# A change to a kernel

A Trainium2 kernel in Tile. Each change is traced through the code before it is run; then its result is given, and at the end why.

## The inputs

From the reference program:

~~~python
D_MODEL = 1024
BATCH = 1
SEQ = 256
DEPTH = 1
HEAD_DIM = 64
ROPE_DIM = HEAD_DIM // 4
ROPE_THETA = 500000.0
DIFF_HEADS = 4
DIFF_V_DIM = 2 * HEAD_DIM
NSA_HEADS = 8
NSA_KV_HEADS = 2
NSA_GROUP = NSA_HEADS // NSA_KV_HEADS
N_BRANCH = 3
CMP_BLOCK = 32
CMP_STRIDE = 16
CMP_HIDDEN = 4 * HEAD_DIM
SEL_BLOCK = 64
SEL_TOP_N = 16
WINDOW = 512
D_FF = 2816
Q_BLOCK = 128
SEL_Q_CHUNK = 64
MIX_WIDTH = DIFF_HEADS * DIFF_V_DIM + NSA_HEADS * HEAD_DIM
IN_SIZES = (DIFF_HEADS * 2 * HEAD_DIM, DIFF_HEADS * 2 * HEAD_DIM, DIFF_HEADS * DIFF_V_DIM,
            NSA_HEADS * HEAD_DIM) + (NSA_KV_HEADS * HEAD_DIM,) * 6 + (NSA_HEADS * N_BRANCH,)
IN_WIDTH = sum(IN_SIZES)
EPS = 1e-6
NEG_INF = -1e30
FORCE_SCORE = 1e9
DEPTH_2 = 2
ATTN_HEADS = 16
ATTN_KV_HEADS = 4
ATTN_GROUP = ATTN_HEADS // ATTN_KV_HEADS
ATTN_HEAD_DIM = 64
ATTN_Q_DIM = ATTN_HEADS * ATTN_HEAD_DIM
ATTN_KV_DIM = ATTN_KV_HEADS * ATTN_HEAD_DIM
ATTN_IN_DIM = ATTN_Q_DIM + 2 * ATTN_KV_DIM
WINDOW_2 = 128
def setup_inputs(seed=0):
    out = dict(first_inputs(seed))
    for name, value in second_inputs(seed + 1).items():
        if name != "x":
            out[name + "_2"] = value
    return out
def setup_inputs(seed=0):
    import zlib
    import numpy as np
    out = dict(_drawn_inputs(seed))
    spreads = {}
    factors = {'lambda_k1': 8.0,
     'lambda_q2': 8.0,
     'cmp_pe_k': 8.0,
     'attn_q_gain_2': 7.648,
     'attn_k_gain_2': 8.0,
     'gdn_norm_2': 3.486,
     'ffn_conv_b_2': 5.572,
     'attn_sinks_2': 8.0}
    for name, (base, spread) in spreads.items():
        noise = np.random.default_rng([zlib.crc32(name.encode()), seed]).standard_normal(out[name].shape)
        drawn = base * np.exp(spread * noise) if base else spread * noise
        out[name] = jnp.asarray(drawn.astype(out[name].dtype))
    for name, factor in factors.items():
        out[name] = (out[name] * factor).astype(out[name].dtype)
    return out
~~~

## The kernel

This version passes the check below. Parts that the changes do not touch are left out, as marked.

~~~python
import numpy as np
from contextlib import ExitStack, nullcontext
import concourse.bass as bass
import concourse.tile as tile
from concourse import mybir
from concourse._compat import with_exitstack
F32 = mybir.dt.float32
BF16 = mybir.dt.bfloat16
F32R = mybir.dt.float32r
I32 = mybir.dt.int32
AF = mybir.ActivationFunctionType
OP = mybir.AluOpType
AX = mybir.AxisListType
PSUM = bass.MemoryType.PSUM
DRAM = bass.MemoryType.DRAM
LAG = 5
NRAW = 3
NBIG = 12
U = 1.3
LEAD = 8
ALT = 'tr', 'lin', 'xn'
CMP = 15.0, 3.0, 0.8
W2K = dict(ws=(4, 4), wp=(2, 2), wt=(2, 1), wa=(2, 1))
NORM = 8.0
EPS = 1e-6
HALVES = slice(0, 64), slice(64, 128)
DEC = "c0", 2.0
CHAIN = 0.85
FILL = "z1", "v0", "kq1", "oa", "z2", "v1", "z3"
ENG = dict(z1=2, v0=3, oa=3, z2=2, z3=2, v1=3)
PRI = dict()
MP = 0, 1
MAGIC = 1597463007.0
BIG = 1e30
INV_FREQ = [1.0, 0.1939227432012558, 0.03760603070259094, 0.007292664609849453,
            0.0014142135623842478, 0.00027424818836152554, 5.3182957344688475e-05,
            1.0313385246263351e-05]
def split_bits(v, bits):
    m, e = np.frexp(v)
    hi = np.ldexp(np.round(m * 2.0 ** bits), int(e) - bits)
    return float(hi), v - hi
def host_consts():
    p = np.arange(128)
    cols, at = [], {}
    def put(name, a):
        a = np.asarray(a, np.float32).reshape(128, -1)
        at[name] = (sum(c.shape[1] for c in cols), a.shape[1])
        cols.append(a)
    put("idn", np.eye(128))
    causal = np.where(p[None, :] <= p[:, None], 0.0, -BIG)
    put("mask", np.concatenate([np.zeros((128, 128)), np.where(p[None, :] > p[:, None], 0.0, -BIG), causal], 1))
# ... lines 52 to 65 left out
    for b in (16,):
        s, d = p[:, None], p[None, :]
        m = (s // (2 * b) == d // (2 * b)) & (s // b % 2 == 0) & (d // b % 2 == 1)
        put(f"lv{b}", np.where(m, -1.0, 0.0) + np.eye(128))
    put("tri", (p[:, None] <= p[None, :]))
    y = np.arange(2)[None, :, None]
    s = np.arange(16)[None, None, :]
# ... lines 73 to 75 left out
    put("mb", np.where(p[:, None] // 16 == np.arange(8)[None, :], 0.5, 0.0))
    return np.ascontiguousarray(np.concatenate(cols, 1)), at
class Kern:
    def __init__(self, ctx, tc, ins, at, out):
        self.tc, self.nc, self.i, self.out = tc, tc.nc, ins, out
        nc = self.nc
        def pool(n, b, **k):
            return ctx.enter_context(tc.tile_pool(name=n, bufs=b, **k))
        self.per = pool("per", 1)
        self.raw = pool("raw", NRAW)
        self.wk = pool("wk", 2)
        self.k = self.flip = 0
        self.turns = {}
        self.alt = False
        self.sm = pool("sm", 2)
        self.big = pool("big", NBIG)
        self.ps = pool("ps", 2, space=PSUM)
        self.dr = pool("dr", 1, space=DRAM)
        self.units, self.gains, self.pend = {}, {}, set()
        self.ahead = LAG
        self.turn = 0
        self.x = [self.per.tile([128, 1024], F32, name=f"x{t}") for t in range(2)]
        for t in range(2):
            nc.sync.dma_start(self.x[t], ins["x"][0, t * 128:t * 128 + 128, :])
        cst = self.per.tile([128, ins["consts"].shape[1]], F32, name="cst")
        nc.sync.dma_start(cst, ins["consts"])
        self.c = {n: cst[:, o:o + w] for n, (o, w) in at.items()}
        self.idn = self.c["idn"]
        self.xTh = self.per.tile([128, 8, 256], F32R, name="xTh")
        self.xTl = self.per.tile([128, 8, 256], F32R, name="xTl")
        self.r = [None, None]
        self.junk = self.per.tile([128, 512], BF16, name="junk")
    def slot(self, name, dt=F32):
        t = self.big.tile([128, 2048], dt, name=name, tag="big")
        if name != "u":
            self.nc.gpsimd.memset(t[:, 0:1].bitcast(F32), 0.0)
        return t
    def work(self, tag, *sh):
        k = self.side(tag)
        t = self.wk.tile([128, 512], F32, name=f"{tag}{k}", bufs=W2K[tag][k])
        if not sh:
            return t
        pat = " ".join("abcd"[:len(sh)])
        n = int(np.prod(sh))
        return t[:, :n].rearrange(f"p ({pat}) -> p {pat}", **dict(zip("abcd", sh))) if len(sh) > 1 else t[:, :n]
    def small(self, name, n, bufs=1, dt=F32):
        sh = [128, n] if isinstance(n, int) else [128, *n]
        return self.sm.tile(sh, dt, name=f"{name}_{self.k}", bufs=bufs)
    def mid(self, name, n=1024, bufs=1, dt=F32):
        return self.wk.tile([128, n], dt, name=f"{name}_{self.side(name)}", bufs=bufs)
    def on(self, k, gen):
        while True:
            was, self.k = self.k, k
            r = next(gen, None)
            self.k = was
            if r is None:
                return
            yield r
    def side(self, tag):
        if tag not in ALT or not self.alt:
            return self.k
        self.turns[tag] = self.turns.get(tag, 1) ^ 1
        return self.turns[tag]
    def bank(self, tag, k=None):
        q = self.ps.tile([128, 512], F32, name=f"{tag}{self.side(tag)}", bufs=2)
        return q if k is None else q.rearrange("p (k n) -> p k n", k=k)
    def unit(self, W, k0, nk, c0, ncol, rows=None, shared=False, eng=None):
        key = (W.tensor.name, W.offset, k0, c0)
        if shared:
            self.pend ^= {key}
        if key in self.units:
            return self.units[key]
        nc = self.nc
        n = nk * ncol
        raw = self.raw.tile([128, 1024], F32, name="raw")
        def v(t):
            return t[:, :n].rearrange("p (k c) -> p k c", c=ncol)
        if rows is None:
            nc.sync.dma_start(v(raw), W[k0 * 128:(k0 + nk) * 128, c0:c0 + ncol]
                              .rearrange("(k p) c -> p k c", p=128))
        else:
            for j, r in enumerate(rows):
                nc.sync.dma_start(raw[j * 64:j * 64 + 64, :ncol], W[r:r + 64, c0:c0 + ncol])
        u = self.slot("u", F32R)
        hi, lo = u[:, :1024], u[:, 1024:]
        with self.sooner("u"):
            nc.scalar.copy(hi[:, :n], raw[:, :n])
            (eng or nc.vector.tensor_tensor)(lo[:, :n], raw[:, :n], hi[:, :n], op=OP.subtract)
        self.units[key] = (v(hi), v(lo))
        return self.units[key]
    def sooner(self, what):
        n = PRI.get(what, 0)
        return self.tc.high_priority(n) if n else nullcontext()
    def pick(self, what):
        n = ENG.get(what, 0)
        v, g = self.nc.vector.tensor_tensor, self.nc.gpsimd.tensor_tensor
        def sub(lo, raw, hi, op):
            self.turn += 1
            (g if n and self.turn % n == 0 else v)(lo, raw, hi, op=op)
        return sub
    def gain(self, g):
        key = (g.tensor.name, g.offset)
        if key not in self.gains:
            t = self.wk.tile([128, 1024], F32, name="gb")
            self.nc.sync.dma_start(t, g[None, :].to_broadcast([128, 1024]))
            self.gains[key] = t
        return self.gains[key]
    def bcast_load(self, pool, name, src, n):
        t = pool.tile([128, n], F32, name=name)
        self.nc.sync.dma_start(t, src[None, :].to_broadcast([128, n]))
        return t
    def split(self, hi, lo, src, col=None):
        if col is None:
            self.nc.scalar.copy(hi, src)
            self.nc.vector.tensor_tensor(lo, src, hi, op=OP.subtract)
        else:
            self.nc.scalar.activation(hi, src, AF.Copy, scale=col)
            self.nc.vector.scalar_tensor_tensor(lo, src, col, hi, op0=OP.mult, op1=OP.subtract)
    def mm3(self, out, xh, xl, wh, wl, first, last):
        mm = self.nc.tensor.matmul
        mm(out, xh, wh, start=first, stop=False)
        mm(out, xh, wl, start=False, stop=False)
        mm(out, xl, wh, start=False, stop=last)
    def rsqrt1(self, s, inv, post, keep):
        g = self.nc.gpsimd
        c = post / inv ** 0.5
        y = self.small(keep, 1, 2)
        h, p = (self.small(f"r{n}", 1) for n in "hp")
        g.tensor_scalar(y.bitcast(I32), s.bitcast(I32), -0.5, MAGIC + np.log2(c) * 2.0 ** 23,
                        op0=OP.mult, op1=OP.add)
        g.tensor_scalar(h, s, -0.5 / c ** 2, None, op0=OP.mult)
        for _ in range(3):
            g.tensor_scalar(p, y, y[:, 0:1], h[:, 0:1], op0=OP.mult, op1=OP.mult)
            g.tensor_scalar(y, p, 1.5, y[:, 0:1], op0=OP.add, op1=OP.mult)
        return y
    def rsqrtn(self, ss, inv, eps, keep=None):
        g = self.nc.gpsimd
        n = ss.shape[1]
        a, p = (self.small(f"r{k}{n}", n) for k in "ap")
        y = self.small(keep, n, 2) if keep else self.small(f"ry{n}", n)
# ... lines 216 to 224 left out
    def rsqrtv(self, ss, eps):
        v = self.nc.vector
        a, y, p = (self.small(f"v{k}", ss.shape[1]) for k in "ayp")
        v.tensor_scalar(a, ss, eps, None, op0=OP.add)
        v.tensor_scalar(y.bitcast(I32), a.bitcast(I32), -0.5, MAGIC, op0=OP.mult, op1=OP.add)
        for _ in range(3):
            v.scalar_tensor_tensor(p, y, -0.5, y, op0=OP.mult, op1=OP.mult)
            v.tensor_tensor(p, p, a, op=OP.mult)
            v.scalar_tensor_tensor(y, p, 1.5, y, op0=OP.add, op1=OP.mult)
        return y
    def row_rsqrt(self, src, post=1.0, keep="ry"):
        nc = self.nc
        ss = [self.small(f"ss{h}", 1) for h in range(2)]
        junk = self.junk
        for h in range(2):
            nc.scalar.activation(junk, src[h], AF.Square, accum_out=ss[h])
        s = self.small("ss", 1)
        nc.gpsimd.tensor_scalar(s, ss[0], ss[1][:, 0:1], EPS * 1024.0, op0=OP.add, op1=OP.add)
        return self.rsqrt1(s, 1.0 / 1024.0, post, keep)
    def prenorm(self, t, g, late):
        nc = self.nc
        x, gb = self.x[t], self.gain(g)
# ... lines 247 to 260 left out
    def transposes(self, srcs):
        p, n = srcs[0].shape
        q = self.bank("tr")
        v = q[:n, :len(srcs) * p].rearrange("n (k p) -> n k p", p=p)
        for j, s in enumerate(srcs):
            self.nc.tensor.transpose(v[:, j, :], s, self.idn[:p, :p])
        return v
    def post_norm(self, t, q, g, scale):
        nc = self.nc
        gb = self.gain(g)
        y = self.mid("xn")
        r = self.row_rsqrt(q, scale)
        sl = [slice(0, 512), slice(512, 1024)]
        for h in range(2):
            nc.vector.tensor_tensor(y[:, sl[h]], q[h], gb[:, sl[h]], op=OP.mult)
        for h in range(2):
            nc.vector.scalar_tensor_tensor(self.x[t][:, sl[h]], y[:, sl[h]], r[:, 0:1],
                                           self.x[t][:, sl[h]], op0=OP.mult, op1=OP.add)
    def residual(self, t, q):
        for h in range(2):
            self.residual_half(t, h, q[h])
    def residual_half(self, t, h, q):
        xs = self.x[t][:, h * 512:h * 512 + 512]
        self.nc.vector.tensor_tensor(xs, q, xs, op=OP.add)
    def linA(self, t, W, c0, ncol, evac, eng=None):
        q = self.bank("lin")
        nk = 2 if ncol > 128 else 8
        for k0 in range(0, 8, nk):
            wh, wl = self.unit(W, k0, nk, c0, ncol, shared=True, eng=eng)
            for k in range(nk):
                kk = k0 + k
# ... lines 292 to 297 left out
    def linK(self, t, W, kts, hh, hl, fin, rows=None, k_off=0, eng=None):
        q = [self.bank("lin") for _ in range(2)]
        for n, k in enumerate(kts):
            wh, wl = self.unit(W, k + k_off, 1, 0, 1024, rows(k) if rows else None, shared=True, eng=eng)
            xh, xl = (z[k // 8][:, k % 8, t * 128:t * 128 + 128] for z in (hh, hl))
            for h in range(2):
                s = slice(h * 512, h * 512 + 512)
                self.mm3(q[h], xh, xl, wh[:, 0, s], wl[:, 0, s], n == 0, n == len(kts) - 1)
            if n == len(kts) - 1:
                fin(t, q)
            yield U
    def linH(self, t, W, kts, hh, hl, fin, rows):
        us = []
        for h in range(2):
            q = self.bank("lin")
            for n, k in enumerate(kts):
                if h == 0:
                    us.append(self.unit(W, k, 1, 0, 1024, rows(k), shared=True))
                xh, xl = (z[0][:, k, t * 128:t * 128 + 128] for z in (hh, hl))
                s = slice(h * 512, h * 512 + 512)
# ... lines 318 to 321 left out
    def linB(self, W, ct, eng=None):
        v = self.bank("lin", 2)
        mm = self.nc.tensor.matmul
        for k0 in (0, 4):
            wh, wl = self.unit(W, k0, 4, ct * 128, 256, eng=eng)
            for j in range(2):
                for k in range(4):
# ... lines 329 to 336 left out
    def conv(self, acc, g, taps, bias):
        nc, n = self.nc, len(taps)
        if bias is None:
            nc.scalar.activation(acc, g, AF.Copy, scale=taps[-1])
        else:
            nc.scalar.activation(acc, g, AF.Identity, bias=bias, scale=taps[-1])
        for d in range(1, n):
            nc.vector.scalar_tensor_tensor(acc[:, d:], g[:, :256 - d], taps[n - 1 - d], acc[:, d:],
                                           op0=OP.mult, op1=OP.add)
    def columns(self, name, rows):
        n = sum(r.shape[0] for r in rows)
        a = self.work("wa", 128)
        o = 0
        for r in rows:
            self.nc.sync.dma_start(a[o:o + r.shape[0], :], r)
            o += r.shape[0]
        q = self.transposes([a[:n, :]])
        c = self.per.tile([128, n], F32, name=name)
        self.nc.scalar.copy(c, q[:, 0, :])
        return c
    def ffn_setup(self):
        i = self.i
        self.fcv = [self.columns(f"cv{l}", [i["ffn_conv_2"][l].rearrange("k (c p) -> (k c) p", p=128),
                                            i["ffn_conv_b_2"][l].rearrange("(c p) -> c p", p=128),
                                            i["gdn_norm_2"]])
                    for l in range(2)]
        self.gnc = self.fcv[0][:, 96:97]
    def glu_lead(self, t, st):
        if "uT" not in st:
            st["uT"] = self.slot("uT").rearrange("p (k n) -> p k n", k=8)
        for c0 in range(0, LEAD * 128, 512):
            def evac(q, c0=c0):
                tmp = self.work("wa")
                self.nc.scalar.activation(tmp, q, AF.Copy, scale=self.r[t][:, 0:1])
                p = self.transposes([tmp[:, j * 128:j * 128 + 128] for j in range(4)])
                self.nc.scalar.copy(st["uT"][:, c0 // 128:c0 // 128 + 4, t * 128:t * 128 + 128], p)
            yield from self.linA(t, st["Wu"], c0, 512, evac)
    def rms_row(self):
        nc = self.nc
        p = self.bank("tr")
        for t in range(2):
            d = self.work("wa", 128)
            nc.gpsimd.tensor_scalar(d, self.idn, self.r[t][:, 0:1], None, op0=OP.mult)
            nc.tensor.matmul(p[:, t * 128:t * 128 + 128], self.c["tri"][:, 127:128].to_broadcast([128, 128]), d,
                             start=True, stop=True)
        row = self.wk.tile([128, 256], F32, name="rrow", bufs=1)
        nc.scalar.copy(row, p[:, 0:256])
        return row[:, None, :].to_broadcast([128, 2, 256])
    def glu_both(self, st):
        nc = self.nc
        row = self.rms_row()
        hh, hl = st["hh"], st["hl"] = [], []
        setups = st.get("setups", [])
        for c in range(0, st["FF"] // 128, 2):
            if setups and c >= 4:
                setups.pop(0)()
            if c % 8 == 0:
                for z, n in ((hh, "hh"), (hl, "hl")):
                    z.append(self.slot(n, F32R).rearrange("p (k n) -> p k n", k=8))
            self.flip ^= 1
            self.k = self.flip
            g = self.linB(st["Wg"], c)
            sg = self.work("ws", 2, 256)
            if "conv" in st:
                cv = self.fcv[st["conv"]]
# ... lines 402 to 410 left out
            if c >= LEAD:
                nc.gpsimd.tensor_tensor(sg, sg, row, op=OP.mult)
            u = st["uT"][:, c:c + 2, :] if c < LEAD else self.linB(st["Wu"], c)
            h = self.work("wp", 2, 256)
            nc.vector.tensor_tensor(h, sg, u, op=OP.mult)
            self.split(*(z[c // 8][:, c % 8:c % 8 + 2, :] for z in (hh, hl)), h)
            yield 4 * U if c < LEAD else 8 * U
    def glu(self, t, st):
        yield from self.glu_lead(t, st)
        yield lambda: self.glu_both(st)
        yield from self.linK(t, st["Wd"], range(st["FF"] // 128), st["hh"], st["hl"], st["fin"])
    def rope_tables(self, tabs, r):
        out = [self.small(f"rt{k}", 16) for k in range(2)]
        for o, z in zip(out, tabs):
            self.nc.gpsimd.tensor_scalar(o, z, r, None, op0=OP.mult)
        return out
    def rope(self, q, d, cos, sin):
        nc = self.nc
        sh = list(q.shape[:-1]) + [16]
        n = int(np.prod(sh[1:]))
        a = self.mid("ra", 128)[:, :n]
# ... lines 432 to 443 left out
    def mask(self, t, kind):
        m = self.c["mask"].rearrange("p (b n) -> p b n", n=128)
        return m[:, 2:3] if t == 0 else m[:, kind::2 - kind]
    def scores(self, lhs, rhs, nk):
        v = self.bank("tr")[:, :len(lhs) * nk].rearrange("p (h k) -> p h k", k=nk)
        for j, (a, b) in enumerate(zip(lhs, rhs)):
            self.nc.tensor.matmul(v[:, j, :], a, b, start=True, stop=True)
        return v
    def softmax(self, q, mask, scale=None, sink=None):
        nc = self.nc
        H, nk = q.shape[1:]
        s = self.work("ws", H, nk)
        mx, nm, rs, r = (self.small(n, 4, 4) for n in ("mx", "nm", "rs", "rr"))
# ... lines 457 to 475 left out
    def probsT(self, s):
        H, nk = s.shape[1:]
        nb = nk // 128
        p = self.transposes([s[:, h, b * 128:b * 128 + 128] for b in range(nb) for h in range(H)])
        o = self.work("wp", nb * H, 128)
        self.nc.any.tensor_copy(o, p)
        return o.rearrange("p (b h) n -> p b h n", b=nb)
    def pipelined(self, items, depth=2):
        q = []
        for start, finish in items:
            q.append((finish, start()))
            yield 1.5
            if len(q) >= depth:
                f, a = q.pop(0)
                f(a)
                yield 1.2
        for f, a in q:
            f(a)
            yield 1.2
    def kv_pair(self, qT, kT, v, on, mask, first, last, scale=(None, None), sink=(None, None),
                gate=(None, None)):
        nc = self.nc
        hg, nk = len(qT[0]), kT[0].shape[1]
        nb = nk // 128
        def start():
            q = [self.bank("tr")[:, :hg * nk].rearrange("p (h k) -> p h k", k=nk) for _ in range(2)]
            for j in range(hg):
                for g in range(2):
                    nc.tensor.matmul(q[g][:, j, :], qT[g][j], kT[g], start=True, stop=True)
            out = []
            for g in range(2):
                s, r = self.softmax(q[g], mask, scale[g], sink[g])
                if gate[g] is not None:
                    nc.vector.tensor_tensor(r[:, :hg], r[:, :hg], gate[g], op=OP.mult)
                out.append((s, r))
            return out
        def finish(a):
            pT = []
            for s, r in a:
                for j in range(hg):
                    nc.vector.tensor_scalar(s[:, j, :], s[:, j, :], r[:, j:j + 1], None, op0=OP.mult)
                pT.append(self.probsT(s))
            for kb in range(nb):
                for g in range(2):
                    nc.tensor.matmul(on(g), v[g][kb], pT[g][:, kb], start=(first and kb == 0),
                                     stop=(last and kb == nb - 1), skip_group_check=True)
        return start, finish
    def mix_setup(self):
        nc, i = self.nc, self.i
        l4 = self.work("wa", 4, 64)
        for j, n in enumerate(("lambda_q1", "lambda_k1", "lambda_q2", "lambda_k2")):
            nc.sync.dma_start(l4[:, j, :], i[n][0][None, :].to_broadcast([128, 64]))
        pr = self.work("wa", 2, 64)
        nc.vector.tensor_tensor(pr, l4[:, 0::2, :], l4[:, 1::2, :], op=OP.mult)
        sm = self.sm.tile([128, 2], F32, name="lsum")
        nc.vector.tensor_reduce(sm, pr, axis=AX.X, op=OP.add)
        nc.scalar.activation(sm, sm, AF.Exp)
        self.lam = self.per.tile([128, 1], F32, name="lam")
        nc.vector.tensor_scalar(self.lam, sm[:, 0:1], sm[:, 1:2], 0.8 - 0.6, op0=OP.subtract, op1=OP.add)
        self.subln = self.bcast_load(self.per, "subln", i["diff_subln"][0], 128)
        nc.vector.tensor_scalar(self.subln, self.subln, 0.8, None, op0=OP.mult)
        self.w2 = self.per.tile([128, 2, 2, 64], F32, name="w2")
        for j, n in enumerate(("cmp_k_w2", "cmp_v_w2")):
            nc.sync.dma_start(self.w2[:, j], i[n][0].rearrange("(k p) c -> p k c", p=128))
        self.pe = self.columns("pe", [i[n][0].rearrange("(k a) d -> k (a d)", a=2)
                                      for n in ("cmp_pe_k", "cmp_pe_v")])
    def split_slots(self, st):
        for n in ("mh", "ml"):
            st[n] = [self.slot(n, F32R).rearrange("p (k n) -> p k n", k=8)]
    def carve(self, tiles):
        tiles = list(tiles)
        o = 2048
        cur = None
        def take(*sh):
            nonlocal o, cur
            n = int(np.prod(sh))
            if o + n > 2048:
                cur, o = tiles.pop(0), 0
            v = cur[:, o:o + n]
            o += n
            return v.rearrange("p (a b) -> p a b", a=sh[0]) if len(sh) == 2 else v
        return take
    def mix_alloc(self, st):
        take = self.carve([self.slot(f"mx{k}") for k in range(3)])
        st["qdT"] = [take(4, 128) for _ in range(2)]
        st["kdT"] = take(4, 256)
        st["dv"] = [take(512) for _ in range(2)]
        st["nqT"] = [take(4, 128) for _ in range(2)]
        st["kT"] = [take(256) for _ in range(2)]
        st["v"] = [[take(128) for _ in range(2)] for _ in range(2)]
        st["gate"] = [take(8, 3) for _ in range(2)]
        st["vcB"] = take(8, 64)
        self.split_slots(st)
        st["kcvc"] = self.dr.tile([256, 256], F32, name="kcvc")
    def mixer(self, t, st):
# ... lines 571 to 573 left out
        W = i["w_in"][0]
# ... lines 575 to 577 left out
        rh = self.small("rh", 1)
        nc.gpsimd.tensor_scalar(rh, r, 0.5, None, op0=OP.mult)
        nk = 128 * (t + 1)
        mask = self.mask(t, 0)
        def heads(dst_of):
            def evac(q):
                d = self.work("wa")
                nc.scalar.activation(d, q, AF.Copy, scale=r)
                self.rope(q.rearrange("p (h d) -> p h d", d=64), d.rearrange("p (h d) -> p h d", d=64), cos, sin)
                p = self.transposes([d[:, j * 128:j * 128 + 128] for j in range(4)])
                nc.any.tensor_copy(dst_of, p)
            return evac
        def ev_dv(q):
            nc.scalar.activation(st["dv"][t], q, AF.Copy, scale=r)
        def ev_nq(q):
            d = self.work("wa")
            dv = d.rearrange("p (i g d) -> p g i d", i=4, g=2)
            qv = q.rearrange("p (g i d) -> p g i d", g=2, i=4)
            nc.scalar.activation(dv, qv, AF.Copy, scale=r)
            self.rope(qv, dv, cos, sin)
            p = self.transposes([d[:, j * 128:j * 128 + 128] for j in range(4)])
            nc.any.tensor_copy(st["nqT"][t], p)
        def kv_branch(q, b):
            d = self.mid("kr", 128, 2)
            nc.scalar.activation(d, q[:, 0:128], AF.Copy, scale=r)
            self.rope(q[:, 0:128].rearrange("p (h d) -> p h d", d=64), d.rearrange("p (h d) -> p h d", d=64), cos, sin)
            p = self.transposes([d])
            nc.any.tensor_copy(st["kT"][b][:, ts], p[:, 0, :])
            nc.scalar.activation(st["v"][b][t], q[:, 128:256], AF.Copy, scale=r)
        def ev_4(q):
            d = self.work("wa", 256)
            nc.scalar.activation(d, q[:, 0:256], AF.Copy, scale=r)
            nc.sync.dma_start(st["kcvc"][ts, :], d)
            kv_branch(q[:, 256:512], 0)
        def ev_5(q):
            kv_branch(q[:, 0:256], 1)
            g = st["gate"][t]
            nc.scalar.activation(g, q[:, 256:280].rearrange("p (h b) -> p h b", b=3), AF.Tanh, scale=rh[:, 0:1])
            nc.vector.tensor_scalar(g, g, 0.5, 0.5, op0=OP.mult, op1=OP.add)
        def rows(k):
            return None if k < 4 else (512 + (k - 4) * 64, 768 + (k - 4) * 64)
        def proj(*chunks):
            for c0, ev in chunks:
                yield from self.linA(t, W, c0, min(512, 2840 - c0), ev)
        def spare():
            if t == 1:
                yield CMP[0]
                yield from self.compress(st)
        yield from proj((2048, ev_4))
        yield from merge(spare(), self.mix_rest(t, st, proj, heads, ev_dv, ev_nq, ev_5, nk, mask, rows))
    def mix_rest(self, t, st, proj, heads, ev_dv, ev_nq, ev_5, nk, mask, rows):
        ts = slice(t * 128, t * 128 + 128)
        yield from proj((0, heads(st["qdT"][t])), (512, heads(st["kdT"][:, :, ts])), (1024, ev_dv))
        yield from merge(self.diff(t, st, nk, mask), proj((1536, ev_nq), (2560, ev_5)))
        out = self.linK(t, self.i["w_out"][0], range(8), st["mh"], st["ml"], st["fin"], rows)
        yield from self.nsa(t, st, nk, mask)
        yield from out
# ... lines 635 to 639 left out
            def start():
                pr = []
                for m in range(2):
                    rw = slice(m * 64, m * 64 + 64)
                    q = self.scores([st["qdT"][t][rw, h0 + j, :] for j in range(hg)],
                                    [st["kdT"][rw, h0 + j, :nk] for j in range(hg)], nk)
                    pr.append(self.softmax(q, mask))
                return pr
# ... lines 648 to 664 left out
        yield from self.pipelined([item(h0) for h0 in range(0, 4, hg)])
# ... lines 666 to 683 left out
        def on(h0):
            def get(g):
                if not box:
                    box.append(self.bank("lin"))
                return box[0][HALVES[g], h0 * 128:(h0 + hg) * 128]
            return get
        items = []
# ... lines 691 to 706 left out
    def compress(self, st):
# ... lines 708 to 725 left out
        for a, n in enumerate(("cmp_k_w1", "cmp_v_w1")):
            for k0 in range(0, 16, 4):
                raw = self.raw.tile([128, 1024], F32, name="raw")
# ... lines 729 to 754 left out
        kb = self.sm.tile([128, 32], F32, name="kcB", bufs=1)
# ... lines 756 to 793 left out
    def swa_setup(self):
# ... lines 795 to 798 left out
        self.nsink = self.per.tile([128, 16], F32, name="nsink")
        nc.vector.tensor_scalar(self.nsink, self.sink, -1.0, None, op0=OP.mult)
        pi = self.sm.tile([128, 2], I32, name="pos_i")
        nc.sync.dma_start(pi, i["positions_2"][0].rearrange("(t p) -> p t", p=128))
        pf = self.sm.tile([128, 2], F32, name="pos_f")
        nc.vector.tensor_copy(pf, pi)
        sh = [128, 2, 8]
        a, k = (self.sm.tile(sh, F32, name=n) for n in ("ang", "angk"))
# ... lines 807 to 816 left out
        hp = self.sm.tile([128, 1], F32, name="halfpi")
        nc.vector.memset(hp, float(np.pi / 2))
        ab = self.sm.tile(sh, F32, name="anga")
        nc.vector.scalar_tensor_tensor(ab, a, -1.0, a, op0=OP.mult, op1=OP.max)
        self.cs2 = self.per.tile([128, 2, 2, 16], F32, name="cs2")
# ... lines 822 to 824 left out
    def swa(self, t, st):
# ... lines 826 to 833 left out
        W = i["attn_w_in_2"][0]
        cos, sin = self.cs2[:, 0, t, :], self.cs2[:, 1, t, :]
        r = self.r[t][:, 0:1]
        def ev_q(ch):
            def evac(q):
# ... lines 839 to 847 left out
                rq = st["rq", t, ch] = self.rsqrtn(ss, 1.0, 64.0 * EPS, "rq")
                nc.gpsimd.tensor_scalar(rq, rq, r, None, op0=OP.mult)
                p = self.transposes([d[:, j * 128:j * 128 + 128] for j in range(4)])
                nc.any.tensor_copy(st["qT"][t][:, ch * 4:ch * 4 + 4, :], p)
            return evac
        def ev_kv(q):
# ... lines 854 to 863 left out
            rk = self.rsqrtn(ss, 1.0 / 64.0, EPS)
            nc.gpsimd.tensor_scalar(rk, rk, r, None, op0=OP.mult)
            nc.vector.tensor_tensor(dv, dv, rk[:, :, None].to_broadcast([128, 4, 64]), op=OP.mult)
            p = self.transposes([d[:, j * 128:j * 128 + 128] for j in range(2)])
            nc.any.tensor_copy(st["kT"][:, :, ts], p)
        def rows(k):
            p, j = divmod(k, 4)
            return ((8 * p + j) * 64, (8 * p + 4 + j) * 64)
# ... lines 872 to 878 left out
    def swa_heads(self, t, st, p):
# ... lines 880 to 883 left out
        def on(h0):
            def get(g):
                if not box:
                    box.append(self.bank("lin"))
                return box[0][HALVES[g], h0 * 128:(h0 + hg) * 128]
            return get
        items = []
        for h0 in range(0, 4, hg):
            items.append(self.kv_pair(
                [[st["qT"][t][r, p * 4 + h0 + j, :] for j in range(hg)] for r in HALVES],
                [st["kT"][r, p, :nk] for r in HALVES],
# ... lines 895 to 897 left out
                sink=[[z[:, kv * 4 + h0:kv * 4 + h0 + hg] for z in (self.sink, self.nsink)] for kv in (2 * p, 2 * p + 1)]))
        yield from self.pipelined(items)
        ts = slice(t * 128, t * 128 + 128)
        self.split(st["mh"][0][:, p * 4:p * 4 + 4, ts], st["ml"][0][:, p * 4:p * 4 + 4, ts],
                   box[0].rearrange("p (k n) -> p k n", n=128))
        yield 1.0
    def gdn_setup(self):
        nc, i = self.nc, self.i
        self.dtb = self.bcast_load(self.per, "dtb", i["gdn_dt_bias_2"][0], 16)
        self.nal = self.bcast_load(self.per, "nal", i["gdn_a_log_2"][0], 16)
        nc.scalar.activation(self.nal, self.nal, AF.Exp)
        nc.vector.tensor_scalar(self.nal, self.nal, -1.0, None, op0=OP.mult)
        self.gcv = self.columns("gcv", [i["gdn_conv_2"][0].rearrange("k (c p) -> (k c) p", p=128)])
    def gdn_alloc(self, st):
        st["gcD"] = [self.dr.tile([16, 128], F32, name=f"gcD{z}") for z in range(2)]
        st["beta"] = self.sm.tile([128, 2, 16], F32, name="beta", bufs=1)
        for n in ("gc", "ngc", "eg", "sc", "kq", "oh", "ol", "sz", "M", "Q"):
            st[n] = {}
    def gdn_slots(self, st, hf):
        for n in "MQ":
            st[n][hf] = self.slot(n).rearrange("p (h n) -> p h n", h=16)
    def gdn_ba(self, t, st, q):
        nc, g = self.nc, self.nc.gpsimd
        def sm(n):
            return self.small(n, 16)
        be = st["beta"][:, t]
        nc.scalar.activation(be, q[:, 0:16], AF.Tanh, scale=0.5)
        g.tensor_scalar(be, be, 0.5, 0.5, op0=OP.mult, op1=OP.add)
        xa, e, d, s, s2 = (sm(f"sp{k}") for k in range(5))
        nc.vector.tensor_tensor(xa, q[:, 16:32], self.dtb, op=OP.add)
        nc.vector.scalar_tensor_tensor(e, xa, -1.0, xa, op0=OP.mult, op1=OP.max)
        nc.scalar.activation(e, e, AF.Exp, scale=-1.0)
        g.tensor_scalar(xa, xa, 0.0, None, op0=OP.max)
        g.tensor_scalar(d, e, 2.0, None, op0=OP.add)
        nc.vector.reciprocal(d, d)
        g.tensor_tensor(s, e, d, op=OP.mult)
        g.tensor_tensor(s2, s, s, op=OP.mult)
        g.tensor_scalar(d, s2, 1.0 / 15.0, None, op0=OP.mult)
        for k in (13, 11, 9, 7, 5, 3):
            nc.vector.scalar_tensor_tensor(d, d, 1.0 / k, s2, op0=OP.add, op1=OP.mult)
        nc.vector.scalar_tensor_tensor(d, d, 1.0, s, op0=OP.add, op1=OP.mult)
        nc.vector.scalar_tensor_tensor(d, d, 2.0, xa, op0=OP.mult, op1=OP.add)
        gg = sm("gg")
        g.tensor_tensor(gg, d, self.nal, op=OP.mult)
        p = self.bank("tr")
        nc.tensor.matmul(p[:, 0:16], self.c["tri"], gg, start=True, stop=True)
        nc.tensor.matmul(p[:, 16:32], self.c["tri"][:, 127:128].to_broadcast([128, 128]), gg, start=True, stop=True)
        gc, ngc, eg = sm("gc"), sm("ngc"), sm("eg")
        nc.vector.tensor_copy(gc, p[:, 0:16])
        nc.vector.tensor_scalar(ngc, p[:, 0:16], -1.0, None, op0=OP.mult)
        if t == 0:
            nc.vector.tensor_tensor(eg, p[:, 16:32], gc, op=OP.subtract)
            nc.scalar.activation(eg, eg, AF.Exp)
        else:
            nc.scalar.activation(eg, gc, AF.Exp)
            st["neg"] = sm("neg")
            g.tensor_scalar(st["neg"], eg, -1.0, None, op0=OP.mult)
        tp = self.transposes([gc])
        gT = self.mid("kr", 128, 2)
        nc.scalar.copy(gT[:16, :], tp[:, 0, :])
        nc.sync.dma_start(st["gcD"][t], gT[:16, :])
        st["gc"][t], st["ngc"][t], st["eg"][t] = gc, ngc, eg
    def lin_z(self, t, st, ch):
        nc, hf = self.nc, ch // 2
        if hf not in st["sz"]:
            z = self.slot("sz")
            st["sz"][hf] = [z[:, :1024], z[:, 1024:]]
        d = st["sz"][hf][t][:, ch % 2 * 512:ch % 2 * 512 + 512]
        def evac(q):
            th = self.work("wa")
            nc.scalar.activation(th, q, AF.Tanh, scale=0.5)
            nc.vector.scalar_tensor_tensor(d, th, 1.0, q, op0=OP.add, op1=OP.mult)
        yield from self.linA(t, self.i["gdn_w_in_2"][0], 4096 + ch * 512, 512, evac, self.pick(f"z{ch}"))
    def gdn(self, t, st):
        i = self.i
        if "gcD" not in st:
            self.gdn_alloc(st)
        yield from self.linA(t, i["gdn_w_in_2"][0], 6144, 32, lambda q: self.gdn_ba(t, st, q))
        yield from self.lin_z(t, st, 0)
        yield lambda: self.gdn_both(st)
        self.gdn_gate(t, st, 1)
        yield from self.linK(t, i["gdn_w_out_2"][0], range(8), st["oh"][1], st["ol"][1], st["fin"], k_off=8)
    def gdn_conv_pair(self, ct, eng=None):
        nc, cv = self.nc, self.gcv
        self.flip ^= 1
        self.k = self.flip
        g = self.linB(self.i["gdn_w_in_2"][0], ct, eng)
        a = self.work("ws", 2, 256)
        for j in range(2):
            self.conv(a[:, j, :], g[:, j, :], [cv[:, k * 32 + ct + j:k * 32 + ct + j + 1] for k in range(4)], None)
        return a
    def gdn_kq(self, st, hf):
        nc = self.nc
        st["ss", hf] = ss = self.sm.tile([128, 2, 2, 4], F32, name="kqss", bufs=2)
# ... lines 992 to 1025 left out
        def core(hf):
            yield from self.gdn_keys(st, hf)
            yield from self.gdn_base(st, hf)
        def lag(g, t=4 * U):
            yield t
            yield from g
        def z(*chs):
            def tile_z(t):
                for ch in chs:
                    yield from self.lin_z(t, st, ch)
            return merge(self.on(0, tile_z(0)), self.on(1, lag(tile_z(1))))
        def then(*gs):
            for g in gs:
                yield from g
        def out_a():
            yield from merge(*(self.on(t, lag(g) if t else g) for t, g in enumerate(
                self.linK(t, i["gdn_w_out_2"][0], range(8), st["oh"][0], st["ol"][0], self.residual, eng=self.pick("oa"))
                for t in range(2))))
        def gate_a():
            for t in range(2):
                self.gdn_gate(t, st, 0)
                yield 4.0
        def decays(hf):
            self.gdn_slots(st, hf)
            for t in range(2):
                yield from self.gdn_decay(t, st, hf)
        def main(g):
            return self.on(0, g)
        def extra(g):
            return self.on(1, g)
        done = set()
        def after(flag, g):
            while flag not in done:
                yield 0.5
            yield from g
        def mark(flag, g):
            yield from g
            done.add(flag)
# ... lines 1064 to 1086 left out
    def gdn_keys(self, st, hf):
        nc, g = self.nc, self.nc.gpsimd
        kq = st["kq"][hf]
        M, Q = st["M"][hf], st["Q"][hf]
        st["kt"] = self.wk.tile([128, 4, 128], F32, name="kt", bufs=1)
# ... lines 1092 to 1129 left out
    def gdn_base(self, st, hf):
        nc = self.nc
        M = st["M"][hf]
# ... lines 1133 to 1153 left out
        T = tb.rearrange("p (i k) -> p i k", k=16)
# ... lines 1155 to 1170 left out
    def gdn_merges(self, st, hf):
# ... lines 1172 to 1176 left out
        R = [slice(32 * b, 32 * b + 32) for b in range(4)]
        def banks():
            return [self.bank("tr", 16) for _ in range(2)]
        Y = self.work("wp", 16, 32)
# ... lines 1181 to 1201 left out
        Y = self.work("wp", 16, 32)
# ... lines 1203 to 1219 left out
        for z in range(2):
# ... lines 1221 to 1227 left out
            Y = self.work("wp", 8, 64)
# ... lines 1229 to 1235 left out
    def gdn_apply(self, st, hf):
# ... lines 1237 to 1239 left out
        for t in range(2):
            ro, sc = ro_[t], st["sc"][t, hf]
            ts = slice(t * 128, t * 128 + 128)
            for q in range(2):
                hs = slice(q * 4, q * 4 + 4)
                X = X0[:, (t * 2 + q) * 4:(t * 2 + q) * 4 + 4, :]
                if t == 1:
                    p = self.bank("tr", 4)
                    for j in range(2):
                        nc.tensor.matmul(p[:, 2 * j:2 * j + 2, :], kq[:, q * 2 + j, ts],
                                         S1[:, q * 4 + 2 * j:q * 4 + 2 * j + 2, :], start=True, stop=True)
                    for j in range(4):
# ... lines 1252 to 1255 left out
                    for j in range(2):
                        nc.tensor.matmul(p[:, 2 * j:2 * j + 2, :], kq[:, 4 + q * 2 + j, ts],
                                         S1[:, q * 4 + 2 * j:q * 4 + 2 * j + 2, :], start=True, stop=True)
                    qs = self.work("wt", 4, 128)
# ... lines 1260 to 1264 left out
                for j in range(4):
                    nc.tensor.matmul(p[:, j, :], X[:, j, :], ro[:, q * 4 + j, :], start=True, stop=True)
                u = self.work("wp", 4, 128)
                nc.scalar.copy(u, p)
                if t == 0:
# ... lines 1270 to 1274 left out
                    for j in range(2):
                        nc.tensor.matmul(p[:, 2 * j:2 * j + 2, :], kt[:, q * 2 + j, :], ud[:, 2 * j:2 * j + 2, :],
                                         start=True, stop=True)
                    nc.scalar.copy(S1[:, hs, :], p)
                yield 2.0
                p = self.bank("tr", 4)
                for j in range(4):
                    nc.tensor.matmul(p[:, j, :], Q[:, t * 8 + q * 4 + j, :], u[:, j, :], start=True, stop=True)
                if t == 0:
                    nc.any.tensor_copy(ro[:, hs, :], p)
# ... lines 1285 to 1289 left out
            for h in range(8):
                nc.scalar.activation(junk[:, h % 4 * 128:h % 4 * 128 + 128], ro[:, h, :], AF.Square, accum_out=ss[:, h:h + 1])
            g = nc.gpsimd
            f = self.small("of", 8, 4)
            g.tensor_tensor(ss, ss, sc["q2"], op=OP.mult)
# ... lines 1295 to 1298 left out
    def gdn_gate(self, t, st, hf):
# ... lines 1300 to 1308 left out
        for q in range(2):
            p = self.transposes([ro[:, q * 4 + j, :] for j in range(4)])
            self.split(*(st[n][hf][0][:, q * 4:q * 4 + 4, ts] for n in ("oh", "ol")), p, self.gnc)
    def prog(self, t, stages):
        for st in stages:
            self.prenorm(t, st["pre"], st.get("late", True))
            yield NORM
            yield from st["run"](t, st)
        self.nc.sync.dma_start(self.out[0, t * 128:t * 128 + 128, :], self.x[t])
    def build(self, upto=99, first=0):
        i = self.i
        def post(g, scale):
            return lambda t, q: self.post_norm(t, q, g, scale)
        def swiglu(n):
            return dict(run=self.glu, pre=i[n + "_norm_pre"][0], Wg=i[n + "_w_gate"][0], Wu=i[n + "_w_up"][0],
                        Wd=i[n + "_w_down"][0], FF=2816, fin=post(i[n + "_norm_post"][0], 0.5))
        def cglu(l):
            up = i["ffn_w_up_2"][l]
            return dict(run=self.glu, pre=i["ffn_norm_2"][l], Wg=up[:, 0:3072], Wu=up[:, 3072:6144],
                        Wd=i["ffn_w_down_2"][l], FF=3072, fin=self.residual, conv=l)
        stages = [swiglu("ff1"),
                  dict(run=self.mixer, pre=i["mix_norm_pre"][0], fin=post(i["mix_norm_post"][0], 1.0)),
                  swiglu("ff2"),
                  dict(run=self.swa, pre=i["mixer_norm_2"][0], fin=self.residual),
                  cglu(0),
                  dict(run=self.gdn, late=False, pre=i["mixer_norm_2"][1], fin=self.residual),
                  cglu(1)][first:upto]
        stages[0]["setups"] = [self.mix_setup, self.swa_setup, self.ffn_setup, self.gdn_setup]
        if first:
            for f in stages[0].pop("setups"):
                f()
        drive(self.on(0, self.prog(0, stages)), self.on(1, self.prog(1, stages)), LAG * U, lambda: len(self.pend) <= self.ahead)
def merge(*gens):
    live = [[0.0, n, g] for n, g in enumerate(gens)]
    now = 0.0
    while live:
        s = min(live)
        r = next(s[2], None)
        if r is None:
            live.remove(s)
            new = min(live)[0] if live else s[0]
        else:
            s[0] += r
            new = min(live)[0]
        new = max(new, now)
        if new > now or r is not None:
            yield new - now
        now = new
def slow(gen, f):
    for r in gen:
        yield r * f
def drive(g0, g1, lag, room):
    gens, clock, at = (g0, g1), [0.0, lag], [None, None]
    while at != ["end", "end"]:
        free = [n for n in range(2) if at[n] is None]
        if not free:
            for _ in at[0]():
                pass
            clock, at = [0.0, lag], [None, None]
            continue
        n = min(free, key=lambda k: (clock[k], k))
        if len(free) == 2 and not room():
            n = 1
        r = next(gens[n], "end")
        if isinstance(r, (int, float)):
            clock[n] += r
        else:
            at[n] = r
@with_exitstack
def tile_two_blocks(ctx, tc, ins, at, out, upto=99, first=0):
    Kern(ctx, tc, ins, at, out).build(upto, first)
_INS = ['x', 'ff1_norm_pre', 'ff1_w_gate', 'ff1_w_up', 'ff1_w_down', 'ff1_norm_post', 'mix_norm_pre', 'w_in',
        'lambda_q1', 'lambda_k1', 'lambda_q2', 'lambda_k2', 'diff_subln', 'cmp_pe_k', 'cmp_k_w1', 'cmp_k_w2',
# ... lines 1382 to 1386 left out
def kernel(**inputs):
    import concourse.bacc as _bacc
    from concourse.bass_utils import run_bass_kernel_spmd as _run
    nc = _bacc.Bacc("TRN2", target_bir_lowering=False, num_devices=1)
    consts, at = host_consts()
    arrays, ins = {}, {}
    for name in _INS + ["consts"]:
        a = consts if name == "consts" else np.ascontiguousarray(inputs[name])
        arrays[f"in_{name}_dram"] = a
        ins[name] = nc.dram_tensor(f"in_{name}_dram", a.shape, mybir.dt.from_np(a.dtype), kind="ExternalInput").ap()
    out = nc.dram_tensor("out_0_dram", (1, 256, 1024), F32, kind="ExternalOutput").ap()
    with tile.TileContext(nc, schedule_with_timeline_sim=True) as tc:
        tile_two_blocks(tc, ins, at, out)
    r = _run(nc, [arrays], core_ids=[0])
    return r.results[0]["out_0_dram"]
~~~

## The check

Each version is built for the chip and then run in the instruction-level simulator with its race detector on. The run must end, and the outputs must be finite and agree with the reference within bounds. A version can fail by a data race, a semaphore race, a deadlock, NaN or inf, wrong values, a read of memory that it has not written, or a refusal by the build. The simulator fills memory that was never written with NaN and refuses most reads of bytes that still belong to an earlier tile. Tile gives a tile its slot at its first write; tiles of one tag take their slots in the order in which the code first writes them, while other ready work may be reordered; a deadlock over slots is found when the kernel is built.

## Change 1, to the kernel above

~~~diff
--- before.py
+++ after.py
@@ -95,16 +95,21 @@
         self.ahead = LAG
         self.turn = 0
         self.x = [self.per.tile([128, 1024], F32, name=f"x{t}") for t in range(2)]
-        for t in range(2):
-            nc.sync.dma_start(self.x[t], ins["x"][0, t * 128:t * 128 + 128, :])
-        cst = self.per.tile([128, ins["consts"].shape[1]], F32, name="cst")
-        nc.sync.dma_start(cst, ins["consts"])
-        self.c = {n: cst[:, o:o + w] for n, (o, w) in at.items()}
-        self.idn = self.c["idn"]
+        self.load_x(0)
+        self.idn = self.per.tile([128, 128], F32, name="idn")
+        nc.sync.dma_start(self.idn, ins["consts"][:, :128])
+        self.cst = self.per.tile([128, ins["consts"].shape[1] - 128], F32, name="cst")
+        self.c = {n: self.cst[:, o - 128:o - 128 + w] for n, (o, w) in at.items() if n != "idn"}
+        self.one = self.per.tile([128, 1], F32, name="one")
+        nc.gpsimd.memset(self.one, 1.0)
         self.xTh = self.per.tile([128, 8, 256], F32R, name="xTh")
         self.xTl = self.per.tile([128, 8, 256], F32R, name="xTl")
         self.r = [None, None]
         self.junk = self.per.tile([128, 512], BF16, name="junk")
+    def load_x(self, t):
+        self.nc.sync.dma_start(self.x[t], self.i["x"][0, t * 128:t * 128 + 128, :])
+    def const_setup(self):
+        self.nc.sync.dma_start(self.cst, self.i["consts"][:, 128:])
     def slot(self, name, dt=F32):
         t = self.big.tile([128, 2048], dt, name=name, tag="big")
         if name != "u":
@@ -377,7 +382,7 @@
         for t in range(2):
             d = self.work("wa", 128)
             nc.gpsimd.tensor_scalar(d, self.idn, self.r[t][:, 0:1], None, op0=OP.mult)
-            nc.tensor.matmul(p[:, t * 128:t * 128 + 128], self.c["tri"][:, 127:128].to_broadcast([128, 128]), d,
+            nc.tensor.matmul(p[:, t * 128:t * 128 + 128], self.one.to_broadcast([128, 128]), d,
                              start=True, stop=True)
         row = self.wk.tile([128, 256], F32, name="rrow", bufs=1)
         nc.scalar.copy(row, p[:, 0:256])
@@ -522,6 +527,7 @@
         return start, finish
     def mix_setup(self):
         nc, i = self.nc, self.i
+        pass
         l4 = self.work("wa", 4, 64)
         for j, n in enumerate(("lambda_q1", "lambda_k1", "lambda_q2", "lambda_k2")):
             nc.sync.dma_start(l4[:, j, :], i[n][0][None, :].to_broadcast([128, 64]))
@@ -941,7 +947,7 @@
         g.tensor_tensor(gg, d, self.nal, op=OP.mult)
         p = self.bank("tr")
         nc.tensor.matmul(p[:, 0:16], self.c["tri"], gg, start=True, stop=True)
-        nc.tensor.matmul(p[:, 16:32], self.c["tri"][:, 127:128].to_broadcast([128, 128]), gg, start=True, stop=True)
+        nc.tensor.matmul(p[:, 16:32], self.one.to_broadcast([128, 128]), gg, start=True, stop=True)
         gc, ngc, eg = sm("gc"), sm("ngc"), sm("eg")
         nc.vector.tensor_copy(gc, p[:, 0:16])
         nc.vector.tensor_scalar(ngc, p[:, 0:16], -1.0, None, op0=OP.mult)
@@ -1337,6 +1343,10 @@
         if first:
             for f in stages[0].pop("setups"):
                 f()
+        self.gain(stages[0]["pre"])
+        if "Wu" in stages[0]:
+            self.unit(stages[0]["Wu"], 0, 2, 0, 512)
+        self.load_x(1); self.const_setup()
         drive(self.on(0, self.prog(0, stages)), self.on(1, self.prog(1, stages)), LAG * U, lambda: len(self.pend) <= self.ahead)
 def merge(*gens):
     live = [[0.0, n, g] for n, g in enumerate(gens)]
~~~

### Trace

1. The diff, in order.
 - `__init__`: the loop over `t` becomes `self.load_x(0)`. `idn` becomes its own `per` tile [128,128] F32, loaded from `consts[:, :128]`. `self.cst` shrinks by 128 columns and its DMA leaves this place. `self.c` is rebuilt with offsets `o - 128` and without "idn". A new `per` tile `one` [128,1] is filled by a gpsimd memset.
 - New methods `load_x(t)` and `const_setup()`. The latter loads `consts[:, 128:]` into `self.cst`.
 - `rms_row`: the stationary operand becomes `self.one.to_broadcast([128, 128])`.
 - `mix_setup`: a `pass`.
 - `gdn_ba`: the same stationary operand change, into `p[:, 16:32]`.
 - `build`: before `drive`, `self.gain(pre)` (tag gb), `self.unit(Wu, 0, 2, 0, 512)` (tags raw and big), then `load_x(1)` and `const_setup()`.

2. Are the new constant offsets right? In `host_consts` the first call is `put("idn", np.eye(128))` with `cols` empty, so `at["idn"] = (0, 128)`. The next is `mask`, with o = 128 and w = 128+128+128 = 384, which becomes `self.cst[:, 0:384]`. `const_setup` copies consts column 128+j to cst column j, so mask lands at 0. For the last name, o + w equals the total width C, so its view ends at C-128, exactly the width of the new tile. A middle name such as `tri` at offset o sits at o-128 in both the DMA and the view. Source and destination of that DMA have the shape [128, C-128]. The mapping is exact.

3. Who writes each constant before its first read? `self.c` holds only views at construction and reads nothing. `const_setup` is traced in `build` just ahead of `drive`. `gain` issues one DMA from DRAM and `unit` reads `raw` and `hi`; neither names `self.c` or `self.x`. All printed readers of `self.c` (`mask`, `gdn_ba`) run inside `drive`, hence are traced after the write, and Tile orders them by the tile's access history. The branch `if first:` would run setups ahead of `const_setup`, but `kernel` calls `tile_two_blocks(tc, ins, at, out)` with `first=0`, so the four setups are popped in `glu_both`. Even in that branch the printed `columns` needs only `self.idn`, loaded in `__init__`.

4. Could x1 be read early? `self.x[1]` is read first by `prenorm(1, ...)` inside `drive`. `load_x(1)` precedes `drive`. `load_x` uses `self.i`, which the first line of `__init__` assigns, so the name exists at `load_x(0)` too.

5. Does any reader still ask for `self.c["idn"]`? The printed uses, in `transposes` and `rms_row`, name `self.idn`. `self.idn[:p, :p]` on a [128,128] tile gives the same values as before. Left-out lines in many functions could name the key, but nothing printed does; they are not guessed at.

6. Is the ones operand the same number? `tri` is `p[:, None] <= p[None, :]`; at column 127 every row p from 0 to 127 satisfies p <= 127, so the column was all 1.0. `one` holds 1.0 on 128 partitions. Broadcast gives a [128,128] stationary view with step 0 along the free dimension, F32 as before, and the column sum over K = 128 of `d` is the diagonal value, as before. In `gdn_ba` it is the full sum of `gg` over 128 rows. The matmul has `start=True` and its output columns 16:32 hold 16 values, matching `gg`.

7. Does a tile object offer `to_broadcast` without a slice? The former operand was a sliced view. The passing code calls `y.bitcast(I32)` and `q.rearrange(...)` directly on tiles fresh from `tile()`, so view methods are reachable on them; `to_broadcast` itself is only printed on sliced views. That is a small residual about the builder and not a visible fault.

8. Memset of `one` on gpsimd: SBUF F32, written once, read by TensorE. The cross-engine wait comes from Tile's tracking of that tile. The Trainium skill's PSUM page bars GpSimd from PSUM only, and this tile is in SBUF. The tile is in `per` with a name no other printed `per` tile uses, so no slot is shared.

9. Early `gain`. The key is `(g.tensor.name, g.offset)`. `prenorm(0)` and `prenorm(1)` of stage 0 compute the same key from `st["pre"]` and get the cached tile. The gb sequence therefore still starts with ff1_norm_pre, followed by the same later gains. Rotation over the two buffers is unchanged.

10. Early `unit`: does it match what `linA` asks? `glu_lead` calls `linA(t, st["Wu"], 0, 512, ...)`: ncol 512 > 128 gives nk = 2, k0 = 0, 2, 4, 6. The first request is key (name, offset, 0, 0), the same as the preload's, with identical shape nk·ncol = 1024, filling hi 0:1024 and lo 1024:2048. The key has no ncol, but the requested 512 agrees.

11. Does the preload upset `pend`? It passes `shared=False`, so `pend` stays empty. Tile 0's request then toggles the key in before the cache return, and tile 1's toggles it out. `room()` returns `len(self.pend) <= 5` with the same values at each step, so `drive` schedules both generators as before.

12. Slot order in big. Formerly uT, u0, u1, ...; now u0, uT, u1, .... By the end of the lead phase: 8 units plus uT, 9 of 12 slots in either order. The 12th tile is reached with the same set before it. Only positions 0 and 1 swap. Could the swap form a cycle? u0's first write, the scalar copy, waits on a DMA into a fresh raw slot; uT's memset waits for no data and only takes its turn in the tag behind that copy. Neither needs a release. Under strict rotation, the thirteenth tile would wait for u0, whose readers are the two lead matmul passes, and the fourteenth for uT, which the `glu_both` loop reads for c = 0..6. Formerly the thirteenth waited for uT, so uT is now needed one tile later, an easier demand. u0 is needed one tile earlier, but its last readers, in tile 1's `glu_lead`, precede every `glu_both` instruction, since `drive` runs the shared part once both generators have arrived.

13. Raw tag: the first raw is u0's in both versions, followed by u1's and the rest. Three buffers, unchanged order.

14. Space: idn adds 512 B per partition and cst loses 512 B; `one` adds 4 B plus padding. The total cannot be formed from the printed lines, but the growth is a padding unit or two.

15. Weighing. Data values are unchanged, each moved load precedes its readers in trace order, and the cached key matches. The riskiest new access is reading `self.cst` views whose DMA moved to `build`; it is closed by `self.load_x(1); self.const_setup()` standing before `drive`. What remains is an unseen `self.c["idn"]`, the builder's handling of `to_broadcast` on a tile, or a tight space total. The forecast is a pass.

Verdict before the run: it passes the check (chance of passing: 94 in 100).

### Result

The version passed the check.

## Why change 1 passed

A near version deadlocked:

~~~text
DeadlockException: Deadlock detected!
Tile wa1_547 (needed by I-548, InstTensorTensor from kernel.py::534) is waiting for a slot of tag 'wa1' (without tag= or offset=, a tile's tag is its name) of pool 'wk' (bufs=1); all of that tag's slots are held by wa1_542.
Tile gb_5330 (needed by I-5331, InstDMACopy from kernel.py::185) is waiting for a slot of tag 'gb' (without tag= or offset=, a tile's tag is its name) of pool 'wk' (bufs=2); all of that tag's slots are held by gb_3495, gb_3525.
[cut]
~~~

From that version to this one:

~~~diff
--- before.py
+++ after.py
@@ -97,8 +97,8 @@
         self.x = [self.per.tile([128, 1024], F32, name=f"x{t}") for t in range(2)]
         self.load_x(0)
-        self.cst = self.per.tile([128, ins["consts"].shape[1]], F32, name="cst")
-        nc.sync.dma_start(self.cst[:, :128], ins["consts"][:, :128])
-        self.c = {n: self.cst[:, o:o + w] for n, (o, w) in at.items()}
-        self.idn = self.c["idn"]
+        self.idn = self.per.tile([128, 128], F32, name="idn")
+        nc.sync.dma_start(self.idn, ins["consts"][:, :128])
+        self.cst = self.per.tile([128, ins["consts"].shape[1] - 128], F32, name="cst")
+        self.c = {n: self.cst[:, o - 128:o - 128 + w] for n, (o, w) in at.items() if n != "idn"}
         self.one = self.per.tile([128, 1], F32, name="one")
         nc.gpsimd.memset(self.one, 1.0)
@@ -110,5 +110,5 @@
         self.nc.sync.dma_start(self.x[t], self.i["x"][0, t * 128:t * 128 + 128, :])
     def const_setup(self):
-        self.nc.sync.dma_start(self.cst[:, 128:], self.i["consts"][:, 128:])
+        self.nc.sync.dma_start(self.cst, self.i["consts"][:, 128:])
     def slot(self, name, dt=F32):
         t = self.big.tile([128, 2048], dt, name=name, tag="big")
@@ -528,4 +528,5 @@
     def mix_setup(self):
         nc, i = self.nc, self.i
+        pass
         l4 = self.work("wa", 4, 64)
         for j, n in enumerate(("lambda_q1", "lambda_k1", "lambda_q2", "lambda_k2")):
@@ -1339,5 +1340,5 @@
                   dict(run=self.gdn, late=False, pre=i["mixer_norm_2"][1], fin=self.residual),
                   cglu(1)][first:upto]
-        stages[0]["setups"] = [self.const_setup, self.mix_setup, self.swa_setup, self.ffn_setup, self.gdn_setup]
+        stages[0]["setups"] = [self.mix_setup, self.swa_setup, self.ffn_setup, self.gdn_setup]
         if first:
             for f in stages[0].pop("setups"):
@@ -1346,5 +1347,5 @@
         if "Wu" in stages[0]:
             self.unit(stages[0]["Wu"], 0, 2, 0, 512)
-        self.load_x(1)
+        self.load_x(1); self.const_setup()
         drive(self.on(0, self.prog(0, stages)), self.on(1, self.prog(1, stages)), LAG * U, lambda: len(self.pend) <= self.ahead)
 def merge(*gens):
~~~

`mix_setup` could most easily have broken. It holds two `wa` tiles at once: `pr = self.work("wa", 2, 64)` is written by a `tensor_tensor` that reads `l4`. `W2K` gives `wa=(2, 1)`, two buffers for k = 0 and one for k = 1.

`glu_both` pops a setup from c = 4 on, before `self.flip ^= 1` and `self.k = self.flip`, so the setup runs with the previous trip's k. `flip` starts at 0: c = 0 sets k = 1, c = 2 sets k = 0, c = 4 sets k = 1. With `mix_setup` first in `stages[0]["setups"]`, it runs at c = 4 with k = 0 and gets two buffers.

The near version put `self.const_setup` first, so `mix_setup` moved to c = 6 with k = 1. Its message says so: `wa1_547` waits with `bufs=1` while `wa1_542` holds the slot. `pr` needs a slot that `l4` gives up only after `pr` is computed. The line `self.load_x(1); self.const_setup()` loads the constants outside the list and keeps the parity. The `gb` line is likely a consequence, since its waiting tile comes much later. The rule follows from the code and the message.

On a chip. No chip run of this version is shown, and a pass in the simulator leaves that open.

The trace in hindsight. The forecast was right. Steps 2 to 4 decided it: offsets and load order hold. The live risk was missed. Step 3 says "the four setups are popped in `glu_both`" but never follows which k each gets.

Step 12 is false in "an easier demand": under its strict rotation, hh, hl and the two first `linB` units are tiles 10 to 13, and tile 14 is needed at c = 2 while `uT` is read until c = 6. Either order would lock; the message shows a wait only when all slots of a tag are held.

The pass settles step 7's `to_broadcast` doubt, step 5's unseen key and step 14's space. Steps 5 and 14 rested on left-out lines.

To carry over. When a setup is added to or moved within a list popped inside a loop that flips the tag index, recount which index each later setup runs under, and compare the tiles it holds at once with that tag's buffers.
